# A change to a kernel

A Trainium2 kernel in raw Bass for eight cores. Each change is traced through the code before it is run; then its result is given, and at the end why.

## The inputs

From the reference program:

~~~python
D_MODEL = 1024
BATCH = 1
SEQ = 16384
DEPTH = 1
HEAD_DIM = 64
ATT_GROUPS = ((128, 1), (512, 4), (2048, 16))
HEADS_PER_GROUP = 4
N_ATT_HEADS = HEADS_PER_GROUP * len(ATT_GROUPS)
ATT_WIDTH = N_ATT_HEADS * HEAD_DIM
ATT_MERGED = HEADS_PER_GROUP * HEAD_DIM
BLK = 128
POOL_WINDOWS = (2, 4, 8, 16)
POOL_GROUP_WIDTH = 3 * D_MODEL // 16
POOL_WIDTH = POOL_GROUP_WIDTH * len(POOL_WINDOWS)
D_FF = 4 * D_MODEL
N_IN = 3 * ATT_WIDTH + POOL_WIDTH + 2 * D_MODEL
NORM_EPS = 1e-6
ALIBI_MAX_BIAS = 8.0
def setup_inputs(seed: int = 0) -> dict:
    key = jax.random.key(seed)
    ks = jax.random.split(key, 12)
    f32 = jnp.float32
    def nrm(k, shape, fan_in):
        return jax.random.normal(k, shape, f32) * (fan_in ** -0.5)
    def gain(k, shape):
        return 1.0 + 0.02 * jax.random.normal(k, shape, f32)
    return {
        "x": jax.random.normal(ks[0], (BATCH, SEQ, D_MODEL), f32),
        "norm_mix_g": gain(ks[1], (DEPTH, D_MODEL)),
        "w_in": nrm(ks[2], (DEPTH, D_MODEL, N_IN), D_MODEL),
        "w_att_out": nrm(ks[3], (DEPTH, ATT_MERGED, D_MODEL), ATT_MERGED),
        "w_pool_grp": nrm(ks[4], (DEPTH, len(POOL_WINDOWS), POOL_GROUP_WIDTH, POOL_GROUP_WIDTH),
                          POOL_GROUP_WIDTH),
        "pool_scale": 1.0 + 0.1 * jax.random.normal(ks[5], (DEPTH, POOL_WIDTH), f32),
        "w_pool_out": nrm(ks[6], (DEPTH, POOL_WIDTH, D_MODEL), POOL_WIDTH),
        "w_out": nrm(ks[7], (DEPTH, D_MODEL, D_MODEL), D_MODEL),
        "norm_mlp_g": gain(ks[8], (DEPTH, D_MODEL)),
        "w_mlp_in": nrm(ks[9], (DEPTH, D_MODEL, D_FF), D_MODEL),
        "w_mlp_out": nrm(ks[10], (DEPTH, D_FF, D_MODEL), D_FF),
        "norm_final_g": gain(ks[11], (D_MODEL,)),
    }
~~~

## The kernel

This version passes the check below. Parts that the changes do not touch are left out, as marked.

~~~python
from contextlib import ExitStack
import numpy as np
import concourse.bass as bass
import concourse.mybir as mybir
from concourse.bass_utils import run_bass_kernel_spmd
F32 = mybir.dt.float32
BF16 = mybir.dt.bfloat16
ALU = mybir.AluOpType
AF = mybir.ActivationFunctionType
NCORES = 8
TOK = 2048
KB = 1024
# ... lines 13 to 23 stand in the diff
AHEAD_SQ = 4
ALLB = (0, 1, 2, 3, 4, 5, 6, 7)
# ... lines 26 to 33 stand in the diff
    def __init__(self):
        self.fills = [0] * 8
        self.turn = {}
        self.at = {}
        self.by = {}
    def take(self, key, pool, by):
        i = self.turn.get(pool, 0)
        self.turn[pool] = i + 1
        b = pool[i % len(pool)]
        self.fills[b] += 1
        self.at[key] = (b, self.fills[b])
        self.by[key] = by
def blocks(gi):
# ... lines 47 to 53 stand in the diff
STAT_OF = {i: n for n, (lo, hi) in enumerate(X_STATS) for i in range(lo, hi)}
def chain_shape(key):
    kind = key[0]
    if kind in ("k", "q"):
        return 8, 512
    if kind == "tr":
# ... lines 60 to 71 left out
CH_PARTS = ([(0, 0, 0, 128)], [(0, 128, 0, 64), (1, 0, 64, 64)], [(1, 64, 0, 128)],
            [(2, 0, 0, 128)], [(2, 128, 0, 64), (3, 0, 64, 64)], [(3, 64, 0, 128)])
def maps(gi):
# ... lines 75 to 92 stand in the diff
        n = first + int((i - lo + 1) * step) - at
        out += [("tr", i)] + chains[at:at + 1] + [("hk", i)] + chains[at + 1:at + n]
# ... lines 95 to 124 stand in the diff
    d, nb = DIL[gi], blocks(gi)
    def part(r, j):
        lo, hi = max(j, 1), min(j + 1, nb)
        return r, j, lo, hi - lo + 1
# ... lines 129 to 136 left out
    if gi == 1:
        return [(2 * u + 1, [2 * u, 2 * u + 1]) for u in range(8)]
    return [(9 * p + 2 * q + 2, [9 * p + 2 * q + i for i in range(3)]) for p in range(2) for q in range(4)]
# ... lines 140 to 147 stand in the diff
        if (rr, jj) == (r, j):
            return o, lo
        o += 128 * n
    return None
def columns(gi, tile):
    return 128 * sum(n for _, _, _, n in TILES[gi][tile][1])
# ... lines 154 to 157 left out
    for key in BESIDE[gi]:
        n, w = chain_shape(key)
        at = 0
# ... lines 161 to 169 left out
def units_in(gi, slot):
    return [u for u, (last, _) in enumerate(UNITS[gi]) if last + LAG == slot]
def ended_in(gi, slot):
    return [key for key, _, end in PIECES[gi][slot] if end == chain_shape(key)[0]]
def out_tiles(gi, u):
    return [("pv", gi, u, 0)] if gi == 2 else [("pv", gi, u, hh) for hh in range(2)]
def plan_banks():
# ... lines 177 to 188 stand in the diff
                        by = "dve"
                    elif key[0] == "hk":
# ... lines 191 to 201 stand in the diff
                B.take((what, j, T), ALLB, "act" if what in ("ga", "gp") else "dve")
    for s in range(16):
        for half in range(2):
            B.take(("wo", s, half), ALLB, "dve")
        if s >= 2:
            B.take(("mtr", s - 2), ALLB, "act")
# ... lines 208 to 219 left out
def build():
# ... lines 221 to 234 left out
    pscale_d = dram("pscale", [96, 8])
# ... lines 236 to 242 left out
    with es:
        arena = es.enter_context(nc.sbuf_tensor("arena", [128, ARENA_KB * 256], F32))
        psf = [es.enter_context(nc.psum_tensor("psf%d" % i, [128, 512], F32)) for i in range(8)]
        def V(off_kb, nbytes, dt=F32, pat=None, **kw):
            off = int(off_kb * KB)
            assert off % 4 == 0 and nbytes % 4 == 0 and off + nbytes <= ARENA_KB * KB, (off, nbytes)
            a = arena[:, off // 4:(off + nbytes) // 4]
            if dt == BF16:
                a = a.bitcast(BF16)
            if pat:
                a = a.rearrange(pat, **kw)
            return a
# ... lines 255 to 258 left out
        pscale = small[:, 8:16]
        ss, rs, rstd = small[:, 16:53], small[:, 53:90], small[:, 90:127]
        ss2, ms2, r2 = small[:, 128:144], small[:, 144:160], small[:, 160:176]
        ss3, rs3, rstd3 = small[:, 176:192], small[:, 192:208], small[:, 208:224]
        uThl = V(53.25, 2 * KB, BF16, "p (k t) -> p k t", k=8)
# ... lines 264 to 302 stand in the diff
        H_AT = [176, 180, 189, 193, 197, 201] + list(range(56, 96, 4))
        hbuf = [V(o, 4 * KB) for o in H_AT]
        gmlp_b, gfin_b = V(136, 4 * KB), V(140, 4 * KB)
        hb = [V(128 + 2 * i, 2 * KB, BF16) for i in range(3)]
        junk_c = V(134, 2 * KB, BF16)
# ... lines 308 to 315 left out
        w_att_v = w_att.rearrange("(k p) n -> p k n", p=128)
# ... lines 317 to 321 left out
        B = plan_banks()
        at, by = B.at, B.by
        def sem(name):
            return es.enter_context(nc.semaphore(name))
        ps_full = [sem("ps_full%d" % i) for i in range(8)]
        ps_done = [sem("ps_done%d" % i) for i in range(8)]
        x_in = [sem("x_in%d" % i) for i in range(NX)]
        xh_in = [sem("xh_in%d" % i) for i in range(NXH)]
        h_in = [sem("h_in%d" % i) for i in range(16)]
        w_ready = [sem("w_ready%d" % i) for i in range(NSLOT)]
        d_ready = [[sem("d%d_ready%d" % (what + 1, i)) for i in range(3)] for what in range(2)]
        ident_in, hone_in, gmix_in, pscale_in = sem("ident_in"), sem("hone_in"), sem("gmix_in"), sem("pscale_in")
        btab_in = {gi: sem("btab_in%d" % gi) for gi in (2, 1, 0)}
        ptab_in, grp_in, wat_in, wo_in = sem("ptab_in"), sem("grp_in"), sem("wat_in"), sem("wo_in")
# ... lines 336 to 342 stand in the diff
        def loaded(e, name):
            i = W_ORDER.index(name)
            e.wait_ge(w_ready[i % NSLOT], 16 * (i // NSLOT + 1))
        def d_loaded(e, fg, what):
            e.wait_ge(d_ready[what][fg % 3], 16 * (fg // 3 + 1))
        def full(e, key):
            b, n = at[key]
            e.wait_ge(ps_full[b], n)
            return psf[b]
        def emptied(e, keys):
            last = {}
            for key in keys:
                b, n = at[key]
                last[b] = max(n, last.get(b, 0))
            for b, n in sorted(last.items()):
                e.wait_ge(ps_done[b], n)
        def claim(e, key):
            b, n = at[key]
            if n > 1:
                e.wait_ge(ps_done[b], n - 1)
# ... lines 363 to 370 left out
        def x_loaded(e, i):
            if i <= 16:
                e.wait_ge(x_in[i % NX], 16 * (i // NX + 1))
            else:
                e.wait_ge(xh_in[(i - 17) % NXH], 16 * ((i - 17) // NXH + 1))
        def key_tokens(gi, n):
            d = DIL[gi]
            t0 = (n // d - 1) * 128 * d + n % d
# ... lines 379 to 404 left out
        def pe_program(pe):
# ... lines 406 to 409 left out
            def chain(key, first, end):
# ... lines 411 to 414 left out
                ps = claim(pe, key) if first == 0 else psf[at[key][0]]
# ... lines 416 to 444 left out
                elif kind == "pz":
                    _, cb, b0, _ = key
# ... lines 447 to 459 left out
                elif kind == "wc":
# ... lines 461 to 463 left out
                    for i in range(first, end):
                        g, c0, row, rows = CH_PARTS[m][i // 2]
# ... lines 466 to 470 left out
                else:
                    _, ch, q0 = key
                    cb = ch // 2
# ... lines 474 to 476 left out
                    for i in range(first, end):
                        q, part = divmod(i, len(CH_PARTS[ch]))
                        bl = 1 + q0 * 4 + q
                        g, _, row, rows = CH_PARTS[ch][part]
# ... lines 481 to 494 left out
                    inst.then_inc(ps_full[at[key][0]], 1)
            pe.wait_ge(ident_in, 16)
            for key in INPUT:
# ... lines 498 to 504 stand in the diff
                    o = (r * blocks(gi) + m - 1) * 128
                    return slice(o, o + 128 * n)
                def product(key, h, tile, r, j, m, o, n, start, stop):
                    c, lo = part_at(gi, tile, r, j)
                    c += 128 * (m - lo)
                    pT = pTl[(t0 + 2 * tile + h % 2) % NPT]
                    return pe.matmul(psf[at[key][0]][:, o:o + 128 * n], lhsT=Vg[:, v_block(gi, r, j), V_COL[h]:V_COL[h] + 128],
                                     rhs=pT[:, c:c + 128 * n], start=start, stop=stop, skip_group_check=True)
                for slot in range(SLOTS[gi]):
                    if slot < len(TILES[gi]):
                        p, parts = TILES[gi][slot]
                        made(made_of(gi, slot))
                        ps = [claim(pe, ("s", gi, slot, hh)) for hh in range(2)]
                        o = 0
                        for i, (r, j, m, n) in enumerate(parts):
                            for hh in range(2):
                                rows = slice(64 * hh, 64 * hh + 64)
# ... lines 522 to 525 left out
                            o += 128 * n
                    for key, first, end in PIECES[gi][slot]:
                        chain(key, first, end)
# ... lines 529 to 537 stand in the diff
                        if gi == 2:
                            m, p = divmod(u, 2)
                            for hh in range(2):
# ... lines 541 to 558 left out
            pe.wait_ge(wat_in, 16)
            for j in range(8):
                jp = j // 2
# ... lines 562 to 566 left out
                for T in range(4):
# ... lines 568 to 570 left out
                    if j == 0 and T == 0:
                        pe.wait_ge(at_done, 16)
# ... lines 573 to 610 left out
        def targets(key):
# ... lines 612 to 631 left out
            if kind == "v":
                _, gi, n0, n1 = key
                b0 = v_block(gi, n0 % DIL[gi], n0 // DIL[gi])
                dst = Vb[gi][:, b0:b0 + n1 - n0, :].rearrange("p b (c x) -> p (b c) x", c=2)
                dst = dst.rearrange("p b (a n) -> p b a n", n=64)[:, :, 0:3:2, :]
                return [(dst, lambda ps: ps[:, :].rearrange("p (b a n) -> p b a n", a=2, n=64))]
            if kind == "pz":
                _, cb, b0, b1 = key
# ... lines 640 to 644 left out
            if kind == "pool":
                _, ch, q0 = key
                return [(pooled[:, ch, q0 * 512:(q0 + 1) * 512], w512)]
            if kind == "tr":
# ... lines 649 to 667 stand in the diff
                if key[0] == "gt":
                    act.wait_ge(pscale_in, 16)
                    for i in range(4):
                        g, kc = 2 * key[1] + i // 2, i % 2
                        inst = act.activation(out=grpT[0:96, g, kc, :], in_=ps[:, :].bitcast(BF16)[0:96, i * 192:(i + 1) * 192],
                                              func=AF.Copy, scale=pscale[0:96, 2 * g + kc:2 * g + kc + 1])
                else:
                    for dst, cut in targets(key):
                        if key[0] == "q":
                            inst = act.activation(out=dst, in_=cut(ps), func=AF.Copy, scale=0.125)
                        else:
                            inst = act.activation(out=dst, in_=cut(ps), func=AF.Copy)
                inst.then_inc(ps_done[at[key][0]], 1)
            def square(i):
# ... lines 682 to 688 stand in the diff
                    if i == 0:
                        act.wait_ge(eps_set, 1)
                    act.wait_ge(squared, i + 1)
                    act.activation(out=rs[:, lo:hi], in_=ss[:, lo:hi], func=AF.Ln, scale=1.0 / 1024.0, bias=eps_c).then_inc(logged, 1)
                    act.wait_ge(logged, n + 1)
                    act.activation(out=rstd[:, lo:hi], in_=rs[:, lo:hi], func=AF.Exp, scale=-0.5).then_inc(rstd_done, 1)
            for i in range(AHEAD_SQ):
                square(i)
            for key in INPUT:
                if key[0] == "tr":
                    if key[1] + AHEAD_SQ < 17:
# ... lines 700 to 731 stand in the diff
                    for key in ended_in(gi, slot):
                        if by[key] == "act":
                            chain_out(key)
                        if key[0] == "tr" and key[1] + 2 < 37:
                            square(key[1] + 2)
# ... lines 737 to 748 stand in the diff
                    j2, T2 = divmod(it - 2, 4)
                    emptied(act, [("at", j2, T2), ("po", j2, T2)])
                for i, what in enumerate(("ga", "gp")):
                    key = (what, j, T)
                    act.activation(out=sg[it % 2][i], in_=w512(full(act, key)), func=AF.Sigmoid).then_inc(ps_done[at[key][0]], 1)
            def turned_out(s):
                key = ("mtr", s)
                act.activation(out=mT[:, 0:8, s * 128:(s + 1) * 128],
                               in_=full(act, key)[:, :].bitcast(BF16)[:, 0:1024].rearrange("p (c t) -> p c t", c=8),
                               func=AF.Copy).then_inc(ps_done[at[key][0]], 1)
            for s in range(16):
# ... lines 760 to 764 left out
                act.activation(out=junk_c, in_=hbuf[s], func=AF.Square, accum_out=ss2[:, s:s + 1]).then_inc(squared2, 1)
            turned_out(14)
            turned_out(15)
            no = 0
            for fg in range(NFG):
                for a in range(4):
                    for b in range(4):
                        key = ("hid", fg, b, a) if fg == 0 else ("hid", fg, a, b)
                        ps = full(act, key)
                        if no >= 2:
                            emptied(act, [hid_order[no - 2]])
                        act.activation(out=rtmp[no % 2], in_=w512(ps), func=AF.Relu).then_inc(relu_done, 1)
                        no += 1
            for s in range(16):
# ... lines 779 to 783 left out
                act.activation(out=junk_c, in_=hbuf[s], func=AF.Square, accum_out=ss3[:, s:s + 1]).then_inc(squared3, 1)
# ... lines 785 to 788 left out
        def dve_program(dve):
            def chain_out(key):
                ps = full(dve, key)
                if key[0] == "gt":
                    dve.wait_ge(pscale_in, 16)
# ... lines 794 to 805 left out
                inst.then_inc(ps_done[at[key][0]], 1)
            def normed(i):
# ... lines 808 to 814 left out
                dve.scalar_tensor_tensor(out=xn(i), in0=xs(i), scalar=rstd[:, i:i + 1], in1=gmix_b,
                                         op0=ALU.mult, op1=ALU.mult).then_inc(xn_done, 1)
# ... lines 817 to 819 left out
                normed(i)
            for key in INPUT:
                if by[key] == "dve":
# ... lines 823 to 850 stand in the diff
                    for key in ended_in(gi, slot):
                        if by[key] == "dve":
                            chain_out(key)
# ... lines 854 to 872 stand in the diff
                s = sg[it % 2]
                if it >= 2:
                    dve.wait_ge(merged_done, it - 1)
                for i, (gate, what) in enumerate((("ga", "at"), ("gp", "po"))):
                    key = (what, j, T)
                    emptied(dve, [(gate, j, T)])
                    dve.tensor_tensor(out=s[2 + i], in0=w512(full(dve, key)), in1=s[i], op=ALU.mult).then_inc(ps_done[at[key][0]], 1)
                emptied(dve, [("at", j, T), ("po", j, T)])
                dve.tensor_tensor(out=mergedT[:, j, T * 512:(T + 1) * 512], in0=s[2], in1=s[3], op=ALU.add).then_inc(merged_done, 1)
            dve.wait_ge(gmlp_in, 16)
            for s in range(16):
                dve.wait_ge(h_in[s], 16)
                for half in range(2):
                    key = ("wo", s, half)
                    hs = slice(half * 512, (half + 1) * 512)
                    dve.tensor_tensor(out=hbuf[s][:, hs], in0=w512(full(dve, key)), in1=hbuf[s][:, hs],
                                      op=ALU.add).then_inc(ps_done[at[key][0]], 1)
# ... lines 890 to 892 left out
                dve.tensor_tensor(out=hb[s % 3], in0=hbuf[s], in1=gmlp_b, op=ALU.mult).then_inc(hb_done, 1)
            dve.wait_ge(squared2, 16)
            dve.tensor_scalar(out=ms2, in0=ss2, scalar1=1.0 / 1024.0, scalar2=1e-6, op0=ALU.mult, op1=ALU.add).then_inc(ms_done, 1)
            dve.wait_ge(ms_done, 1)
            dve.reciprocal(out=r2, in_=ms2).then_inc(r2_done, 1)
            no = 0
            for fg in range(-1, NFG):
                if fg + 1 < NFG:
                    for a in range(4):
                        for b in range(4):
                            fc, T = (b, a) if fg == -1 else (a, b)
                            key = ("hid", fg + 1, fc, T)
                            ps = full(dve, key)
                            dve.wait_ge(relu_done, no + 1)
                            dve.scalar_tensor_tensor(out=hidT[(fg + 1) % 2][:, fc, T * 512:(T + 1) * 512], in0=w512(ps), scalar=0.0,
                                                     in1=rtmp[no % 2], op0=ALU.max, op1=ALU.mult).then_inc(ps_done[at[key][0]], 1)
                            no += 1
                if 0 <= fg and fg != NFG - 2:
                    if fg == 0:
                        dve.wait_ge(r2_done, 1)
                    for s in range(16):
                        for half in range(2):
# ... lines 915 to 917 left out
                            emptied(dve, [before])
                            dve.scalar_tensor_tensor(out=hbuf[s][:, hs], in0=w512(full(dve, key)), scalar=r2[:, s:s + 1],
                                                     in1=hbuf[s][:, hs], op0=ALU.mult, op1=ALU.add).then_inc(ps_done[at[key][0]], 1)
# ... lines 921 to 932 stand in the diff
            dve.wait_ge(rooted3, s + 1)
            dve.reciprocal(out=rstd3[:, s:s + 1], in_=rs3[:, s:s + 1]).then_inc(inverted3, 1)
            dve.wait_ge(inverted3, s + 1)
            dve.scalar_tensor_tensor(out=hbuf[s], in0=hbuf[s], scalar=rstd3[:, s:s + 1], in1=gfin_b,
                                     op0=ALU.mult, op1=ALU.mult).then_inc(scaled, 1)
        def pool_program(pool):
            one2 = float(np.frombuffer(np.uint32(0x3F803F80).tobytes(), dtype=np.float32)[0])
            def weights(i):
                name = W_ORDER[i]
                if i >= NSLOT:
                    full(pool, W_LAST[W_ORDER[i - NSLOT]])
                if name[:2] == "po":
                    g = int(name[2])
                    pool.dma_start(out=w_at[name][0:96], in_=w_po_v[:, g]).then_inc(w_ready[i % NSLOT], 16)
                    return
                if name[:2] == "pz":
                    col = 2304 + 256 * int(name[2])
                elif name[0] == "g":
                    col = (3072 if name[:2] == "ga" else 4096) + 256 * int(name[2])
                else:
# ... lines 953 to 996 stand in the diff
                w1, w2 = w_d(fg)
                if fg == 0:
                    full(pool, ("gp", 5, 3))
                    full(pool, ("ga", 5, 3))
                elif fg < 3:
# ... lines 1002 to 1014 left out
        def sp_program(sp):
            def load_x(i):
                if i <= 16:
                    if i >= NX:
                        sp.wait_ge(xn_done, i - NX + 1)
                    arrived = x_in[i % NX]
                else:
                    if i >= 17 + NXH:
                        sp.wait_ge(xn_done, i - NXH + 1)
                    arrived = xh_in[(i - 17) % NXH]
                gi, r = X_TILES[i]
                if gi == "main":
                    rows = slice(2048 + r * 128, 2048 + (r + 1) * 128)
                else:
                    rows = slice(2048 - 128 * DIL[gi] + r, 2048, DIL[gi])
                sp.dma_start(out=xs(i), in_=xh[rows, :]).then_inc(arrived, 16)
            def load_btab(gi):
                sp.dma_start(out=btab[gi], in_=btab_d[:, gi * 1024:(gi + 1) * 1024].rearrange("p (h q) -> p h q", h=4)
                             ).then_inc(btab_in[gi], 16)
# ... lines 1034 to 1054 stand in the diff
            sp.dma_start(out=gmlp_b, in_=gmlp_d).then_inc(gmlp_in, 16)
            sp.dma_start(out=gfin_b, in_=gfin_d).then_inc(gfin_in, 16)
            for T in range(4):
                full(sp, ("po", 7, T))
            sp.wait_ge(merged_done, 32)
            for s in range(6, 16):
                sp.dma_start(out=hbuf[s], in_=xh[2048 + s * 128:2048 + (s + 1) * 128, :]).then_inc(h_in[s], 16)
            for s in range(16):
                sp.wait_ge(scaled, s + 1)
                sp.dma_start(out=y[s * 128:(s + 1) * 128, :], in_=hbuf[s]).then_inc(y_out, 16)
            sp.wait_ge(y_out, 16 * 16)
# ... lines 1066 to 1136 left out
~~~

## The check

Each version is built for the chip and then run in the instruction-level simulator with its race detector on. The run must end, and the outputs must be finite and agree with the reference within bounds. A version can fail by a data race, a semaphore race, a deadlock, NaN or inf, wrong values, a read of memory that it has not written, or a refusal by the build. The simulator fills memory that was never written with NaN and refuses most reads of bytes that still belong to an earlier tile.

## Change 1, to the kernel above

~~~diff
--- before.py
+++ after.py
@@ -13,11 +13,11 @@
 ARENA_KB = 207
 NEG = -30000.0
 DIL = (1, 4, 16)
+ORDER = (0, 2, 1)
 NFG = 8
 NX, NXH = 6, 2
 NXN, NXNH = 4, 2
 NUH = 2
-NST = 2
 NPT = 8
 LAG = 1
 AHEAD_STT = 3
@@ -26,8 +26,8 @@
 DENSEB = (5, 6, 7)
 SB = (0, 1, 2)
 PVB = (3, 4)
-W_ORDER = (["k0", "q0", "v0", "k1", "v1", "q1", "k2", "v2", "q2", "pz0", "pz1", "pz2"]
-           + ["po%d" % g for g in range(4)] + [w + str(jp) for jp in range(4) for w in ("ga", "gp")])
+W_ORDER = (["k0", "q0", "v0", "k2", "v2", "q2", "k1", "v1", "q1", "pz0"]
+           + ["po%d" % g for g in range(4)] + ["pz1", "pz2"] + [w + str(jp) for jp in range(4) for w in ("ga", "gp")])
 W_COL = {"q": 0, "k": 768, "v": 1536}
 NSLOT = 5
 class Banks:
@@ -47,7 +47,7 @@
     return 16 // DIL[gi]
 def v_pairs(gi, lo, hi):
     return [("v", gi, n, min(n + 2, hi)) for n in range(lo, hi, 2)]
-X_TILES = [("main", s) for s in range(16)] + [(gi, r) for gi in (0, 1, 2) for r in range(DIL[gi])]
+X_TILES = [("main", s) for s in range(16)] + [(gi, r) for gi in ORDER for r in range(DIL[gi])]
 N_MAIN = 16
 HALO = {t: i for i, t in enumerate(X_TILES)}
 X_STATS = [(0, 1), (1, 2), (2, 3), (3, 4)] + [(i, i + 2) for i in range(4, 16, 2)] + [(i, i + 1) for i in range(16, 37)]
@@ -75,18 +75,21 @@
     return ([("k", gi, c, T) for T in range(4) for c in range(2)] + v_pairs(gi, DIL[gi], 16 + DIL[gi])
             + [("q", gi, c, T) for c in range(2) for T in range(4)])
 def input_order():
-    out = [("tr", i) for i in range(4)]
-    for T in range(4):
-        chains = [("k", 0, 0, T), ("k", 0, 1, T), ("q", 0, 0, T), ("q", 0, 1, T)] + v_pairs(0, 4 * T + 1, 4 * T + 5)
-        for s, chain in enumerate(chains):
-            out.append(chain)
-            if s < 4 and T < 3:
-                out.append(("tr", 4 * T + 4 + s))
-            if T == 3 and s == 0:
-                out.append(("tr", 16))
-            if T == 3 and s == 2:
-                out.append(("hk", 16))
-    return out
+    def kq(w, T):
+        return [(w, 0, 0, T), (w, 0, 1, T)]
+    def v(T):
+        return v_pairs(0, 4 * T + 1, 4 * T + 5)
+    def tr(lo, hi):
+        return [("tr", i) for i in range(lo, hi)]
+    def beside(chains, tiles):
+        out = []
+        for i, chain in enumerate(chains):
+            out += [chain] + tiles[i:i + 1]
+        return out
+    return (tr(0, 4) + kq("k", 0) + tr(4, 8) + kq("k", 1)
+            + beside(kq("q", 0) + kq("q", 1) + v(0) + v(1), tr(8, 12))
+            + beside(kq("k", 2) + kq("q", 2) + v(2), tr(12, 16))
+            + beside(kq("k", 3) + kq("q", 3) + v(3), [("tr", 16)])[:4] + kq("q", 3)[1:] + [("hk", 16)] + v(3))
 def with_halo(chains, first, lo, hi, step):
     out, at = chains[:first], first
     for i in range(lo, hi):
@@ -95,30 +98,39 @@
         at += n
     return out + chains[at:]
 def pooling_maps():
-    def pz(cb):
-        return [("pz", cb, b, min(b + 2, 17)) for b in range(0, 17, 2)]
-    def means(cb):
-        return [("pool", ch, q0) for q0 in range(4) for ch in (2 * cb, 2 * cb + 1)]
     wc = [("wc", m, half) for m in range(6) for half in range(2)]
-    out = pz(0) + [("gt", 0), ("gt", 1)] + means(0) + pz(1)
-    last = means(1) + pz(2)
-    for i, key in enumerate(last):
-        out.append(key)
-        if i >= 4 and i - 4 < 12:
-            out.append(wc[i - 4])
-    return out + means(2)
-BESIDE = {0: with_halo(maps(1), 4, 17, 21, 4), 1: with_halo(maps(2), 1, 21, 37, 1.375), 2: pooling_maps()}
+    out, left = [], []
+    for cb in range(3):
+        pz = [("pz", cb, b, min(b + 2, 17)) for b in range(0, 17, 2)]
+        means = [("pool", ch, q0) for q0 in range(4) for ch in (2 * cb, 2 * cb + 1)]
+        for i, key in enumerate(pz):
+            out.append(key)
+            if cb == 0:
+                if i == 2:
+                    out += [("gt", 0), ("gt", 1)]
+                if i >= 4:
+                    out += wc[i - 4:i - 3]
+            elif 1 <= i <= 2:
+                out += left[i - 1:i] + wc[4 + i:5 + i] if cb == 1 else left[i - 1:i]
+            elif cb == 1:
+                out += wc[4 + i:5 + i]
+            if i >= 3:
+                out.append(means[i - 3])
+        left = means[6:]
+    return out + left
+BESIDE = {0: with_halo(maps(2), 5, 17, 27, 1.8), 2: with_halo(with_halo(maps(1), 1, 27, 33, 2), 19, 33, 37, 3), 1: pooling_maps()}
 W_OF = {"pz": lambda key: ["pz%d" % key[1]], "k": lambda key: ["k%d" % key[1]], "q": lambda key: ["q%d" % key[1]],
         "v": lambda key: ["v%d" % key[1]], "hk": lambda key: [w + str(X_TILES[key[1]][0]) for w in "kv"]}
 INPUT = input_order()
 W_LAST = {}
-for key in INPUT + BESIDE[0] + BESIDE[1] + BESIDE[2]:
+for key in INPUT + [key for gi in ORDER for key in BESIDE[gi]]:
     if key[0] in W_OF:
         for name in W_OF[key[0]](key):
             W_LAST[name] = key
 for g in range(4):
     W_LAST["po%d" % g] = ("wc", 2 if g < 2 else 5, 1)
 W_LAST["po0"], W_LAST["po2"] = ("wc", 1, 1), ("wc", 4, 1)
+assert len(set(BESIDE[1])) == 27 + 2 + 12 + 24
 for jp in range(4):
     W_LAST["ga%d" % jp], W_LAST["gp%d" % jp] = ("ga", 2 * jp + 1, 3), ("gp", 2 * jp + 1, 3)
 def score_tiles(gi):
@@ -140,8 +152,7 @@
 TILES = {gi: score_tiles(gi) for gi in (0, 1, 2)}
 UNITS = {gi: product_units(gi) for gi in (0, 1, 2)}
 SLOTS = {gi: len(TILES[gi]) + LAG for gi in (0, 1, 2)}
-FIRST = {0: 0, 1: len(TILES[0]), 2: len(TILES[0]) + len(TILES[1])}
-SLOT0 = {0: 0, 1: SLOTS[0], 2: SLOTS[0] + SLOTS[1]}
+FIRST = {gi: sum(len(TILES[g]) for g in ORDER[:ORDER.index(gi)]) for gi in ORDER}
 def part_at(gi, tile, r, j):
     o = 0
     for rr, jj, lo, n in TILES[gi][tile][1]:
@@ -177,12 +188,12 @@
     B = Banks()
     for key in INPUT:
         B.take(key, ALLB, "dve" if key[0] in ("tr", "v") else "act")
-    for gi in (0, 1, 2):
+    for gi in ORDER:
         n = 0
         for slot in range(SLOTS[gi]):
             if slot < len(TILES[gi]):
                 for hh in range(2):
-                    B.take(("s", gi, slot, hh), SB, "dve")
+                    B.take(("s", gi, slot, hh), SB, "act")
             for key, first, _ in PIECES[gi][slot]:
                 if first == 0:
                     if key[0] == "tr":
@@ -191,11 +202,11 @@
                         by = "act"
                     else:
                         n += 1
-                        by = ("dve" if n % 4 == 0 else "act") if gi == 1 else ("act" if n % 2 else "dve")
+                        by = ("dve" if n % 4 == 0 else "act") if gi == 2 else ("act" if n % 2 else "dve")
                     B.take(key, DENSEB, by)
             for u in units_in(gi, slot):
                 for key in out_tiles(gi, u):
-                    B.take(key, PVB, "act" if gi == 0 else "dve")
+                    B.take(key, PVB, "act" if gi == 0 and key[3] == 0 else "dve")
     for j in range(8):
         for T in range(4):
             for what in ("ga", "gp", "at", "po"):
@@ -264,39 +275,38 @@
         def ring(i, pat="p (k n) -> p k n", **kw):
             return V(32 + 4 * (i % NSLOT), 4 * KB, BF16, pat, **kw)
         w_at = {name: ring(i, k=2 if name[:2] == "po" else 8) for i, name in enumerate(W_ORDER)}
-        gmix_b = V(124, 4 * KB)
-        junk_a = V(98, 2 * KB, BF16)
-        uT_halo = [V(o, 2 * KB, BF16, "p (k t) -> p k t", k=8) for o in (191, 205)]
+        gmix_b = V(127, 4 * KB)
+        junk_a = V(124, 2 * KB, BF16)
+        uT_halo = [V(o, 2 * KB, BF16, "p (k t) -> p k t", k=8) for o in (193, 195)]
         def xs(i):
-            return V(144 + 4 * (i % NX), 4 * KB) if i <= 16 else V(64 + 4 * ((i - 17) % NXH), 4 * KB)
+            return V(144 + 4 * (i % NX), 4 * KB) if i <= 16 else V(184 + 4 * ((i - 17) % NXH), 4 * KB)
         def xn(i):
-            return V(168 + 2 * (i % NXN), 2 * KB, BF16) if i <= 16 else V((96, 142)[(i - 17) % NXNH], 2 * KB, BF16)
+            return V(168 + 2 * (i % NXN), 2 * KB, BF16) if i <= 16 else V((110, 205)[(i - 17) % NXNH], 2 * KB, BF16)
         def turned_in(i):
             if i < 16:
                 return uT[:, 0:8, i * 128:(i + 1) * 128]
             return uThl if i == 16 else uT_halo[(i - 17) % NUH]
-        q_at, k_at, v_at = {0: 72, 1: 56, 2: 88}, {0: 80, 1: 128, 2: 72}, {0: 100, 1: 176, 2: 100}
+        q_at, k_at, v_at = {0: 112, 1: 136, 2: 176}, {0: 135, 1: 80, 2: 94}, {0: 80, 1: 112, 2: 56}
         n_blk = {gi: (blocks(gi) + 1) * DIL[gi] for gi in (0, 1, 2)}
         Q = {gi: V(q_at[gi], 8 * KB, BF16, "p (c t) -> p c t", c=2) for gi in q_at}
         KT = {gi: V(k_at[gi], 512 * n_blk[gi], BF16, "p (r c j t) -> p r c j t", c=2, j=blocks(gi) + 1, t=128) for gi in k_at}
         Vb = {gi: V(v_at[gi], 768 * n_blk[gi], BF16, "p (b n) -> p b n", n=384) for gi in v_at}
         V_COL = (0, 64, 192, 256)
         def v_block(gi, r, j):
-            return (r // 8) * 16 + j * 8 + r % 8 if gi == 2 else j * DIL[gi] + r
-        sT = [V(193 + 2 * i, 2 * KB) for i in range(NST)]
+            return j * DIL[gi] + r
         pTl = [V(197 + i, KB, BF16) for i in range(NPT)]
         acc = V(144, 32 * KB, F32, "p (h t) -> p h t", h=4)
-        btab = {gi: V((113, 138, 124)[gi], 4 * KB, F32, "p (h q) -> p h q", h=4) for gi in (0, 1, 2)}
-        lnd, rcp = V(96, 2 * KB), V(98, 2 * KB)
+        btab = {gi: V((120, 90, 131)[gi], 4 * KB, F32, "p (h q) -> p h q", h=4) for gi in (0, 1, 2)}
+        lnd, rcp = V(188.5, 2 * KB), V(190.5, 2 * KB)
         aT = V(128, 8 * KB, BF16, "p (c t) -> p c t", c=2)
         pzk = V(176, 17 * 512, BF16, "p (b n) -> p b n", n=256)
-        grp = V(136, 3 * KB, BF16, "p (g k n) -> p g k n", g=4, k=2)
-        grpT = V(139, 3 * KB, BF16, "p (g k n) -> p g k n", g=4, k=2)
+        grp = V(94, 3 * KB, BF16, "p (g k n) -> p g k n", g=4, k=2)
+        grpT = V(97, 3 * KB, BF16, "p (g k n) -> p g k n", g=4, k=2)
         ptab = V(205, 2 * KB, BF16, "p (g r t) -> p g r t", g=4, r=2)
-        ptab0 = V(142, 1 * KB, BF16, "p (g t) -> p g t", g=4)
+        ptab0 = V(127, 1 * KB, BF16, "p (g t) -> p g t", g=4)
         Wc = V(100, 12 * KB, BF16, "p (m n) -> p m n", m=6)
         pooled = V(56, 24 * KB, BF16, "p (m t) -> p m t", m=6)
-        wat = V(185, 4 * KB, BF16, "p (k n) -> p k n", k=2)
+        wat = V(184.5, 4 * KB, BF16, "p (k n) -> p k n", k=2)
         mergedT = V(144, 32 * KB, BF16, "p (k t) -> p k t", k=8)
         sg = [[V(80 + 2 * (4 * i + j), 2 * KB) for j in range(4)] for i in range(2)]
         wo = V(112, 16 * KB, BF16, "p (k n) -> p k n", k=8)
@@ -336,7 +346,7 @@
         gmlp_in, gfin_in = sem("gmlp_in"), sem("gfin_in")
         eps_set, ones_set = sem("eps_set"), sem("ones_set")
         squared, logged, rstd_done, xn_done = sem("squared"), sem("logged"), sem("rstd_done"), sem("xn_done")
-        pt_done, ln_done, rcp_done, at_done = sem("pt_done"), sem("ln_done"), sem("rcp_done"), sem("at_done")
+        biased, ln_done, rcp_done, at_done = sem("biased"), sem("ln_done"), sem("rcp_done"), sem("at_done")
         merged_done, hb_done, squared2, ms_done, r2_done = sem("merged_done"), sem("hb_done"), sem("squared2"), sem("ms_done"), sem("r2_done")
         relu_done, squared3, rooted3, inverted3, scaled, y_out = (sem("relu_done"), sem("squared3"), sem("rooted3"),
                                                                   sem("inverted3"), sem("scaled"), sem("y_out"))
@@ -498,7 +508,7 @@
                 if key[0] in ("k", "q"):
                     made([("tr", 4 * key[3] + s) for s in range(4)])
                 chain(key, 0, chain_shape(key)[0])
-            for gi in (0, 1, 2):
+            for gi in ORDER:
                 K, Vg = KT[gi], Vb[gi]
                 t0 = 2 * FIRST[gi]
                 def columns_of(r, m, n):
@@ -529,9 +539,9 @@
                     for u in units_in(gi, slot):
                         last, tiles = UNITS[gi][u]
                         if u == 0:
-                            pe.wait_ge(ones_set, 2 * gi + 2)
+                            pe.wait_ge(ones_set, 2 * ORDER.index(gi) + 2)
                         made(values_of(gi, u))
-                        pe.wait_ge(pt_done, t0 + 2 * last + 2)
+                        emptied(pe, [("s", gi, t, hh) for t in tiles for hh in range(2)])
                         keys = out_tiles(gi, u)
                         for key in keys:
                             claim(pe, key)
@@ -649,19 +659,21 @@
                 return [(turned_in(key[1]), lambda ps: ps[:, :].bitcast(BF16)[:, 0:1024].rearrange("p (c t) -> p c t", c=8))]
             raise ValueError(key)
         def stage_begins(e, gi):
-            if gi:
-                for key in out_tiles(gi - 1, len(UNITS[gi - 1]) - 1):
+            if gi != ORDER[0]:
+                g = ORDER[ORDER.index(gi) - 1]
+                for key in out_tiles(g, len(UNITS[g]) - 1):
                     full(e, key)
-                emptied(e, [("s", gi - 1, len(TILES[gi - 1]) - 1, hh) for hh in range(2)])
+                emptied(e, [("s", g, len(TILES[g]) - 1, hh) for hh in range(2)])
         def last_reader(no):
-            gi = max(g for g in (0, 1, 2) if 2 * FIRST[g] <= no)
+            gi = [g for g in ORDER if 2 * FIRST[g] <= no][-1]
             slot, hh = divmod(no - 2 * FIRST[gi], 2)
             u = max(u for u, (_, tiles) in enumerate(UNITS[gi]) if slot in tiles)
             return out_tiles(gi, u)[0 if gi == 2 else hh]
-        def acc_of(m):
-            return acc.rearrange("p h (i r) -> p h r i", r=16)[:, :, 2 * m:2 * m + 2, :]
-        def by_two(t):
-            return t.rearrange("p (h r i) -> p h r i", h=2, r=2)
+        def class_of(t, gi, r):
+            d = DIL[gi]
+            return t[..., r:r + (2048 // d - 1) * d + 1:d]
+        def two_classes(t, m):
+            return t.rearrange("p h (i r) -> p h r i", r=16)[:, :, 2 * m:2 * m + 2, :]
         def act_program(act):
             def chain_out(key):
                 ps = full(act, key)
@@ -682,7 +694,9 @@
                 x_loaded(act, i)
                 if i:
                     act.wait_ge(squared, i)
-                act.activation(out=junk_a, in_=xs(i), func=AF.Square, accum_out=ss[:, i:i + 1]).then_inc(squared, 1)
+                if i >= 17 + NXNH:
+                    full(act, ("tr", i - NXNH))
+                act.activation(out=junk_a if i <= 16 else xn(i), in_=xs(i), func=AF.Square, accum_out=ss[:, i:i + 1]).then_inc(squared, 1)
                 n = STAT_OF[i]
                 lo, hi = X_STATS[n]
                 if i == hi - 1:
@@ -700,32 +714,35 @@
                         square(key[1] + AHEAD_SQ)
                 elif by[key] == "act":
                     chain_out(key)
-            def reciprocal_of(m):
-                emptied(act, out_tiles(2, 2 * m + 1))
+            def reciprocal_of(u):
+                r, p = divmod(u, 2)
+                emptied(act, out_tiles(1, u))
                 for hh, den in enumerate((slice(64, 128), slice(0, 64))):
-                    n = 2 * m + hh
-                    if m:
+                    n = 2 * u + hh
+                    if u:
                         act.wait_ge(rcp_done, n - 1)
-                    act.activation(out=by_two(lnd)[den], in_=acc_of(m)[den, hh:4:2], func=AF.Ln).then_inc(ln_done, 1)
+                    act.activation(out=lnd[den, :], in_=class_of(acc[den, 2 * p + hh, :], 1, r), func=AF.Ln).then_inc(ln_done, 1)
                 for hh, den in enumerate((slice(64, 128), slice(0, 64))):
-                    n = 2 * m + hh
+                    n = 2 * u + hh
                     num = slice(64 * hh, 64 * hh + 64)
                     act.wait_ge(ln_done, n + 1)
-                    if m:
+                    if u:
                         act.wait_ge(at_done, n - 1)
                     act.activation(out=rcp[num, :], in_=lnd[den, :], func=AF.Exp, scale=-1.0).then_inc(rcp_done, 1)
             act.wait_ge(xn_done, 17)
-            for gi in (0, 1, 2):
+            for gi in ORDER:
                 t0 = 2 * FIRST[gi]
                 stage_begins(act, gi)
                 for slot in range(SLOTS[gi]):
                     for hh in range(2 if slot < len(TILES[gi]) else 0):
                         no = t0 + 2 * slot + hh
                         n = columns(gi, slot)
-                        emptied(act, [("s", gi, slot, hh)])
+                        key = ("s", gi, slot, hh)
                         if no >= NPT:
                             full(act, last_reader(no - NPT))
-                        act.activation(out=pTl[no % NPT][:, 0:n], in_=sT[no % NST][:, 0:n], func=AF.Exp).then_inc(pt_done, 1)
+                        act.wait_ge(biased, no + 1)
+                        act.activation(out=pTl[no % NPT][:, 0:n], in_=psf[at[key][0]][:, 0:n],
+                                       func=AF.Exp).then_inc(ps_done[at[key][0]], 1)
                     if gi == 0 and slot == 0:
                         square(17)
                         square(18)
@@ -737,12 +754,11 @@
                     for u in units_in(gi, slot):
                         if gi == 0:
                             p, q4 = divmod(u, 4)
-                            for hh in range(2):
-                                key = ("pv", 0, u, hh)
-                                act.activation(out=acc[:, 2 * p + hh, q4 * 512:(q4 + 1) * 512], in_=full(act, key)[:, :],
-                                               func=AF.Copy).then_inc(ps_done[at[key][0]], 1)
-                        if gi == 2 and u % 2:
-                            reciprocal_of(u // 2)
+                            key = ("pv", 0, u, 0)
+                            act.activation(out=acc[:, 2 * p, q4 * 512:(q4 + 1) * 512], in_=full(act, key)[:, :],
+                                           func=AF.Copy).then_inc(ps_done[at[key][0]], 1)
+                        if gi == 1:
+                            reciprocal_of(u)
             for it in range(32):
                 j, T = divmod(it, 4)
                 if it >= 2:
@@ -823,28 +839,24 @@
                     chain_out(key)
                 if key[0] == "tr" and key[1] + AHEAD_STT < 17:
                     normed(key[1] + AHEAD_STT)
-            for gi in (0, 1, 2):
+            for gi in ORDER:
                 t0 = 2 * FIRST[gi]
                 stage_begins(dve, gi)
                 dve.wait_ge(btab_in[gi], 16)
                 for slot in range(SLOTS[gi]):
                     for hh in range(2 if slot < len(TILES[gi]) else 0):
                         p, parts = TILES[gi][slot]
-                        no = t0 + 2 * slot + hh
-                        key = ("s", gi, slot, hh)
-                        ps = full(dve, key)
-                        if no >= NST:
-                            dve.wait_ge(pt_done, no - NST + 1)
+                        ps = full(dve, ("s", gi, slot, hh))
                         tab = btab[gi][:, 2 * p + hh, :]
-                        to = sT[no % NST]
                         if columns(gi, slot) == 512:
-                            dve.tensor_tensor(out=to.rearrange("p (a n) -> p a n", a=2), in0=ps[:, :].rearrange("p (a n) -> p a n", a=2),
-                                              in1=tab.unsqueeze(1).broadcast_to([128, 2, 256]), op=ALU.add).then_inc(ps_done[at[key][0]], 1)
+                            halves = ps[:, :].rearrange("p (a n) -> p a n", a=2)
+                            dve.tensor_tensor(out=halves, in0=halves, in1=tab.unsqueeze(1).broadcast_to([128, 2, 256]),
+                                              op=ALU.add).then_inc(biased, 1)
                         elif columns(gi, slot) == 384:
-                            dve.tensor_tensor(out=to[:, 0:128], in0=ps[:, 0:128], in1=tab[:, 128:256], op=ALU.add)
-                            dve.tensor_tensor(out=to[:, 128:384], in0=ps[:, 128:384], in1=tab, op=ALU.add).then_inc(ps_done[at[key][0]], 1)
+                            dve.tensor_tensor(out=ps[:, 0:128], in0=ps[:, 0:128], in1=tab[:, 128:256], op=ALU.add)
+                            dve.tensor_tensor(out=ps[:, 128:384], in0=ps[:, 128:384], in1=tab, op=ALU.add).then_inc(biased, 1)
                         else:
-                            dve.tensor_tensor(out=to[:, 0:128], in0=ps[:, 0:128], in1=tab[:, 0:128], op=ALU.add).then_inc(ps_done[at[key][0]], 1)
+                            dve.tensor_tensor(out=ps[:, 0:128], in0=ps[:, 0:128], in1=tab[:, 0:128], op=ALU.add).then_inc(biased, 1)
                     if gi == 0 and slot == 0:
                         normed(17)
                         normed(18)
@@ -854,19 +866,25 @@
                         if key[0] == "tr" and key[1] + 2 < 37:
                             normed(key[1] + 2)
                     for u in units_in(gi, slot):
-                        if gi == 1:
+                        if gi == 0:
+                            p, q4 = divmod(u, 4)
+                            key = ("pv", 0, u, 1)
+                            dve.tensor_copy(out=acc[:, 2 * p + 1, q4 * 512:(q4 + 1) * 512],
+                                            in_=full(dve, key)[:, :]).then_inc(ps_done[at[key][0]], 1)
+                        elif gi == 2:
+                            m, p = divmod(u, 2)
+                            key = ("pv", 2, u, 0)
+                            dst = two_classes(acc, m)[:, 2 * p:2 * p + 2]
+                            dve.tensor_tensor(out=dst, in0=full(dve, key)[:, 0:512].rearrange("p (h r i) -> p h r i", h=2, r=2),
+                                              in1=dst, op=ALU.add).then_inc(ps_done[at[key][0]], 1)
+                        else:
                             r, p = divmod(u, 2)
                             for hh in range(2):
                                 key = ("pv", 1, u, hh)
-                                dst = acc[:, 2 * p + hh, r:r + 511 * 4 + 1:4]
+                                dst = class_of(acc[:, 2 * p + hh, :], 1, r)
                                 dve.tensor_tensor(out=dst, in0=full(dve, key)[:, 0:512], in1=dst, op=ALU.add).then_inc(ps_done[at[key][0]], 1)
-                        if gi == 2:
-                            m, p = divmod(u, 2)
-                            key = ("pv", 2, u, 0)
-                            dst = acc_of(m)[:, 2 * p:2 * p + 2]
-                            dve.tensor_tensor(out=dst, in0=by_two(full(dve, key)[:, 0:512]), in1=dst, op=ALU.add).then_inc(ps_done[at[key][0]], 1)
-                            if p and m:
-                                quotients(dve, m - 1)
+                            if u:
+                                quotients(dve, u - 1)
             quotients(dve, 7)
             for it in range(32):
                 j, T = divmod(it, 4)
@@ -921,12 +939,13 @@
                         if fg == NFG - 1 and s:
                             final(dve, s - 1)
             final(dve, 15)
-        def quotients(dve, m):
+        def quotients(dve, u):
+            r, p = divmod(u, 2)
             for hh in range(2):
                 rows = slice(64 * hh, 64 * hh + 64)
-                dst = aT.rearrange("p c (i r) -> p c r i", r=16)[rows, :, 2 * m:2 * m + 2, :]
-                dve.wait_ge(rcp_done, 2 * m + hh + 1)
-                dve.tensor_tensor(out=dst, in0=acc_of(m)[rows, hh:4:2], in1=by_two(rcp)[rows], op=ALU.mult).then_inc(at_done, 1)
+                dve.wait_ge(rcp_done, 2 * u + hh + 1)
+                dve.tensor_tensor(out=class_of(aT[rows, p, :], 1, r), in0=class_of(acc[rows, 2 * p + hh, :], 1, r), in1=rcp[rows, :],
+                                  op=ALU.mult).then_inc(at_done, 1)
         def final(dve, s):
             if s == 0:
                 dve.wait_ge(gfin_in, 16)
@@ -953,44 +972,50 @@
                     col = W_COL[name[0]] + 256 * int(name[1])
                 pool.dma_start(out=w_at[name], in_=w_in_v[:, :, col:col + 256]).then_inc(w_ready[i % NSLOT], 16)
             def set_ones(gi):
-                if gi:
-                    pool.wait_ge(ones_set, 2 * gi)
+                n = ORDER.index(gi)
+                if n:
+                    pool.wait_ge(ones_set, 2 * n)
                 words = V(v_at[gi], 768 * n_blk[gi], F32, "p (b c x) -> p b c x", c=2, x=96)
                 pool.memset(words.rearrange("p b c x -> p (b c) x")[:, :, 32:64], one2).then_inc(ones_set, 1)
-                pool.wait_ge(ones_set, 2 * gi + 1)
-                if gi == 2:
-                    ones = Vb[2].rearrange("p (f j r) n -> p f j r n", f=2, j=2)[:, :, 0, :, :]
-                    ones = ones.rearrange("p f r (c x) -> p f (r c) x", c=2)[:, :, :, 64:128]
-                else:
-                    ones = Vb[gi][:, 0:DIL[gi], :].rearrange("p b (c x) -> p (b c) x", c=2)[:, :, 64:128]
+                pool.wait_ge(ones_set, 2 * n + 1)
+                ones = Vb[gi][:, 0:DIL[gi], :].rearrange("p b (c x) -> p (b c) x", c=2)[:, :, 64:128]
                 pool.tensor_scalar(out=ones, in0=ones, scalar1=hone, scalar2=None, op0=ALU.mult).then_inc(ones_set, 1)
+            def group_done(gi):
+                for hh in range(2):
+                    emptied(pool, [("s", gi, len(TILES[gi]) - 1, hh)])
+                for key in out_tiles(gi, len(UNITS[gi]) - 1):
+                    full(pool, key)
             pool.dma_start(out=ident_b, in_=ident_d).then_inc(ident_in, 16)
-            for i in range(3):
-                weights(i)
+            weights(0)
+            pool.wait_ge(xn_done, 4)
+            weights(1)
+            weights(2)
             pool.wait_ge(hone_in, 16)
             set_ones(0)
+            set_ones(2)
+            full(pool, ("tr", 12))
+            for i in range(3, 5):
+                weights(i)
+            full(pool, ("hk", 18))
+            weights(5)
+            full(pool, ("hk", 22))
+            for i in range(6, 8):
+                weights(i)
+            group_done(0)
             set_ones(1)
-            full(pool, ("tr", 10))
-            for i in range(3, 8):
+            for i in range(8, 13):
                 weights(i)
-            full(pool, ("pv", 0, 7, 0))
-            full(pool, ("pv", 0, 7, 1))
-            emptied(pool, [("s", 0, len(TILES[0]) - 1, hh) for hh in range(2)])
-            set_ones(2)
-            weights(8)
-            weights(9)
-            full(pool, ("pv", 1, 7, 0))
-            full(pool, ("pv", 1, 7, 1))
-            emptied(pool, [("s", 1, len(TILES[1]) - 1, hh) for hh in range(2)])
+            group_done(2)
+            pool.wait_ge(xn_done, 37)
+            full(pool, ("hk", 36))
             pool.dma_start(out=grp[0:96], in_=w_grp_v).then_inc(grp_in, 16)
+            weights(13)
             pool.dma_start(out=ptab, in_=ptab_d.rearrange("p (g r t) -> p g r t", g=4, r=2)).then_inc(ptab_in, 16)
             pool.dma_start(out=ptab0, in_=ptab0_d.rearrange("p (g t) -> p g t", g=4)).then_inc(ptab_in, 16)
-            for i in range(10, 12):
+            pool.dma_start(out=wat, in_=w_att_v).then_inc(wat_in, 16)
+            for i in range(14, len(W_ORDER)):
                 weights(i)
-            pool.dma_start(out=wat, in_=w_att_v).then_inc(wat_in, 16)
-            for i in range(12, len(W_ORDER)):
-                weights(i)
-                if W_ORDER[i] == "gp0":
+                if W_ORDER[i] == "gp1":
                     pool.wait_ge(at_done, 16)
                     pool.dma_start(out=wo, in_=w_out_v).then_inc(wo_in, 16)
             for fg in range(NFG):
@@ -1034,21 +1059,23 @@
             load_x(0)
             load_x(1)
             sp.dma_start(out=gmix_b, in_=gmix_d).then_inc(gmix_in, 16)
-            for i in range(2, 5):
-                load_x(i)
+            load_x(2)
+            load_x(3)
             sp.dma_start(out=hone, in_=hone_d).then_inc(hone_in, 16)
-            for i in range(5, 17):
+            for i in range(4, 19):
                 load_x(i)
             load_btab(0)
-            for i in range(17, 19):
+            load_btab(2)
+            sp.dma_start(out=pscale[0:96, :], in_=pscale_d).then_inc(pscale_in, 16)
+            for i in range(19, 29):
                 load_x(i)
+            for key in out_tiles(0, 7):
+                full(sp, key)
             load_btab(1)
-            sp.dma_start(out=pscale[0:96, :], in_=pscale_d).then_inc(pscale_in, 16)
-            for i in range(19, 37):
+            for i in range(29, 37):
                 load_x(i)
-            sp.wait_ge(xn_done, 37)
-            load_btab(2)
-            for key in [("pool", ch, 3) for ch in range(6)] + [("pv", 2, 15, 0)] + [("wc", m, 1) for m in range(6)]:
+            sp.wait_ge(at_done, 16)
+            for key in [("pool", ch, 3) for ch in range(6)] + [("wc", m, 1) for m in range(6)] + [("ga", 1, 0)]:
                 full(sp, key)
             for s in range(6):
                 sp.dma_start(out=hbuf[s], in_=xh[2048 + s * 128:2048 + (s + 1) * 128, :]).then_inc(h_in[s], 16)
~~~

### Trace

1. The diff, in order.
 - Constants: `ORDER = (0, 2, 1)`; `NST` goes; `W_ORDER` puts group 2's weights before group 1's and the `po` weights before `pz1`, `pz2`.
 - `X_TILES` follows `ORDER`: tile 16 is group 0, 17 to 32 are group 2, 33 to 36 are group 1.
 - `input_order`, `pooling_maps` and `BESIDE` are rewritten, with `BESIDE[2]` calling `with_halo` twice.
 - `FIRST` follows `ORDER`; `SLOT0` goes.
 - `plan_banks`: scores are emptied by ACT, group 0's products half by ACT and half by DVE.
 - Arena offsets move for gmix_b, junk_a, Q, KT, Vb, btab, halo xs/xn/uT, lnd/rcp, grp, grpT, ptab0, wat; sT goes.
 - `pt_done` becomes `biased`; DVE adds the bias in PSUM in place; ACT exponentiates from PSUM.
 - `square` writes its discarded output into `xn(i)` for halos.
 - Quotients move from group 2's class pairs to group 1's units.
 - Pool and SP load orders change.

2. Scores. DVE adds with `out=ps[...]` and `.then_inc(biased, 1)`; ACT does `act.wait_ge(biased, no + 1)`, then reads PSUM and increments `ps_done`. Can PE refill the bank under ACT? `claim` waits on `ps_done`, which only ACT now increments for "s". For 384 columns the first add has no increment, but the second follows on the same FIFO engine and carries it. A VectorE fp32 write into PSUM with one PSUM input is legal by the Trainium skill's PSUM page. PE's product waits `emptied(... ("s", gi, t, hh))`, so pTl is written. This closes.

3. Space, stage 0, in KB. V2 56-80, V0 80-92.75, K2 94-110, xn halo 110-112 and 205-207, Q0 112-120, btab0 120-124, junk_a 124-126, gmix 127-131, btab2 131-135, K0 135-143.5, acc 144-176, Q2 176-184, xs halo 184-192, uT_halo 193-197, pTl 197-205. They are disjoint.
 Stage 2: K1 80-90 and btab1 90-94 fall on V0, Q1 136-144 on K0, V1 112-127 on Q0, btab0 and junk_a. The writers wait: `stage_begins` for ACT and DVE, `full(sp, key)` over `out_tiles(0, 7)` before `load_btab(1)`, and `group_done(0)` before `set_ones(1)`.
 Stage 1: pooled, Wc, grp and grpT reuse V2 and K2 after `group_done(2)` or `stage_begins`; ptab0 at 127 reuses gmix after `pool.wait_ge(xn_done, 37)`. These close.

4. `ones_set`: group 0 raises it to 2, group 2 to 4, group 1 to 6. PE waits `2 * ORDER.index(gi) + 2`, that is 2, 4, 6. Agrees.

5. `with_halo` by hand. It starts with `chains[:first]`. Each i adds `[("tr", i)] + chains[at:at + 1] + [("hk", i)] + chains[at + 1:at + n]`.
 `BESIDE[0]`: first 5, i 17 to 26, step 1.8, over 24 chains of group 2. The tiles come out in ascending order.
 `BESIDE[2]`, inner call: first 1, i 27 to 32, step 2, over c0 to c23. n is 2 each time, so index 0 is c0 and each tile takes four entries: tr27 c1 hk27 c2 at 1-4, tile 28 at 5-8, 29 at 9-12, 30 at 13-16, 31 at 17-20 (tr31 c9 hk31 c10), 32 at 21-24 (tr32 c11 hk32 c12), then c13 onward from 25.

6. Outer call: first 19, i 33 to 36, step 3, on that list. `chains[:19]` ends with index 17, tr31, and 18, c9. It cuts inside tile 31, before tile 32.
 i = 33: n = 19 + 3 - 19 = 3, giving tr33, hk31, hk33, c10, tr32; at = 22.
 i = 34: tr34, c11, hk34, hk32, c12; at = 25.
 The order is therefore ... tr31, c9, tr33, hk31, hk33, c10, tr32, tr34, c11, hk34, hk32 ... Tile 33 comes ahead of tile 32. Does any consumer require ascending tiles?

7. First, the two-slot uT_halo. tr31 and tr33 both land in slot 0 (14 % 2 and 16 % 2), and hk31 comes after tr33. Whether DVE's copy-out of tr33 waits for hk31 is in left-out lines 794 to 805, so it is not settled. If it waits, PE can still run hk31, since tr31 is already out; nothing blocks there.

8. Next, the ACT statistics. ACT runs, per ended key, `if key[0] == "tr" and key[1] + 2 < 37: square(key[1] + 2)`. Inside `square`: `act.wait_ge(squared, i)` before the instruction whose `.then_inc(squared, 1)` is the only increment of that semaphore in the printed lines.
 First trips: squares 0 to 3 ahead, then tr0 to tr12 of `INPUT` give 4 to 16, in order, then 17 and 18 at slot 0. Each finds `squared` equal to i after its predecessor.
 Middle: tr17 gives 19, tr26 gives 28, and in stage 2 tr27 gives 29, tr30 gives 32, tr31 gives 33. Squares 0 to 33 are done, so `squared` = 34.
 Next ended "tr" is tr33: it calls square(35), which waits for `squared` >= 35. Square(34) belongs to tr32, later in ACT's own stream.

9. Can something else supply the 35th increment, or can ACT pass tr33 without calling? Keys ended in one slot come from `PIECES[gi][slot]`, cut by lines partly left out, but consumed with `for key, first, end`. Pieces that kept the `BESIDE` order leave tr33 before tr32, whether in one slot or two. The condition 35 < 37 holds. ACT executes in order, so square(34) cannot start. ACT stops.

10. Does everything up to that point run? SP loads x33 after `xn_done` >= 32 and x35 after `xn_done` >= 34, both reached without square(34). In the added `full(act, ("tr", i - NXNH))`, square(35) asks for tr33, whose xn(33) came from tr31's step; PE can issue it. Even if one of these stuck, the result would also be a stop.
 With ACT halted, no later score is exponentiated, `ps_done` for "s" banks stops, PE stops at a claim, DVE's `normed(35)` gets no rstd, and Pool and SP wait behind them.

11. Remaining places. ACT's halo square writes xn(i), then DVE overwrites it after the rstd chain; the tr wait protects the previous reader. Weights: q1 takes k2's slot and waits for hk32, the last k2 reader; it is needed only by the q chains that follow. `reciprocal_of(u)` and `quotients(u - 1)` alternate on `rcp_done` and `at_done`, with 16 in total matching `at_done` 16. wo at 112-128 waits `at_done` 16, which follows all V1 and ptab0 reads in PE order. lnd and rcp at 188.5-192.5 come after the last halo xs read. No further fault.

12. Weighing. The certain fault is the nested `with_halo` cutting at 19: ACT waits for `squared` 35 when it can only be 34, on every schedule. A possible overwrite of uT_halo slot 0 in step 7 hangs on unseen lines, and a guard there is likely. Raw semaphore waits are not shown to be refused by the build, so the forecast is a hang during group 2's stage.

Verdict before the run: it deadlocks (chance of passing: 4 in 100).

### Result

The version deadlocked.

~~~text
DeadlockException: Deadlock detected!
simulate(): machine quiescent with 5 timeline(s) still parked — deadlock:
  Core 0: ACT waits for an instruction of its own.
  Core 0: ACT is stuck at I-8047 (EventSemaphore, just before kernel.py:699): squared (Sem166) is 34 and must be >= 35. ACT I-8049 (Activation, kernel.py:699) would add 1, but comes 2 instructions after this wait, on the same engine; 2 more instructions would add to it.
  Core 0: PL is stuck at I-11484 (EventSemaphore, just before kernel.py:973): ps_full7 (Sem107) is 27 and must be >= 29. PE I-2057 (Matmult, kernel.py:503) would add 1, but comes 19 instructions after I-2038, where PE is stuck; 94 more instructions would add to it.
  Core 0: DVE is stuck at I-9576 (EventSemaphore, just before kernel.py:831): rstd_done (Sem168) is 28 and must be >= 30. ACT I-8053 (Activation, kernel.py:708) would add 1, but comes 6 instructions after I-8047, where ACT is stuck; 2 more instructions would add to it.
  Core 0: SP is stuck at I-11635 (EventSemaphore, just before kernel.py:1055): xn_done (Sem169) is 34 and must be >= 35. DVE I-9579 (TensorScalarPtr, kernel.py:831) would add 1, but comes 3 instructions after I-9576, where DVE is stuck; 2 more instructions would add to it.
  Core 0: PE is stuck at I-2038 (EventSemaphore, just before kernel.py:503): ps_done6 (Sem114) is 26 and must be >= 27. ACT I-8056 (Activation, kernel.py:691) would add 1, but comes 9 instructions after I-8047, where ACT is stuck; 95 more instructions would add to it.
~~~

## Trying a fix

Steps 6 and 8 found this fault: ACT needs `squared` 35, has 34, and its missing increment comes two instructions later. The literal 19 in `BESIDE[2]` cuts inside tile 31. The outer call must start at 25, where tiles 27 to 32 are complete; neither `BESIDE[0]` nor `INPUT` has this slip.

~~~diff
--- before.py
+++ after.py
@@ -119,5 +119,5 @@
         left = means[6:]
     return out + left
-BESIDE = {0: with_halo(maps(2), 5, 17, 27, 1.8), 2: with_halo(with_halo(maps(1), 1, 27, 33, 2), 19, 33, 37, 3), 1: pooling_maps()}
+BESIDE = {0: with_halo(maps(2), 5, 17, 27, 1.8), 2: with_halo(with_halo(maps(1), 1, 27, 33, 2), 25, 33, 37, 2.75), 1: pooling_maps()}
 W_OF = {"pz": lambda key: ["pz%d" % key[1]], "k": lambda key: ["k%d" % key[1]], "q": lambda key: ["q%d" % key[1]],
         "v": lambda key: ["v%d" % key[1]], "hk": lambda key: [w + str(X_TILES[key[1]][0]) for w in "kv"]}
~~~

The prefix of 25 keys ends with c12. Step 2.75 gives the four tiles 2, 3, 3 and 3 of the eleven remaining chains, so none is lost and tiles ascend. hk32 comes earlier, before the q chains whose weight waits for it. The main risk is the last stage, which this run never reached: its `pz` chains now overlap earlier means, and their guard stands in left-out lines. A pass is more likely than not. Chance of passing: 76 in 100.

The patched version deadlocked.

~~~text
DeadlockException: Deadlock detected!
simulate(): machine quiescent with 5 timeline(s) still parked — deadlock:
  Core 0: DVE waits for PE, PE waits for ACT, ACT waits for DVE.
  Core 0: DVE is stuck at I-9727 (EventSemaphore, just before kernel.py:821): ps_full5 (Sem105) is 41 and must be >= 43. PE I-2900 (Matmult, kernel.py:479) would add 1, but comes 3 instructions after I-2897, where PE is stuck; 81 more instructions would add to it.
  Core 0: PE is stuck at I-2897 (EventSemaphore, just before kernel.py:479): ps_done5 (Sem113) is 41 and must be >= 42. ACT I-8253 (Activation, kernel.py:691) would add 1, but comes 10 instructions after I-8243, where ACT is stuck; 81 more instructions would add to it.
[cut]
~~~

### A second try, on top of the first

The first fault is gone; one it hid now shows in group 1's stage. In `pooling_maps`, cb 0 with i = 8 emits wc[4], ("wc", 2, 0). For cb 1 with i = 0, `elif cb == 1` emits wc[4] again. The assertion compares a set, so it misses the duplicate. Bank 5 had 35 fills before this list; the copies, at indices 20 and 23, take fills 42 and 43, and the second `B.take` overwrites `at[key]` with 43. At the first copy PE's claim therefore asks `ps_done5` for 42, while DVE's emptying asks `ps_full5` for 43; both stand at 41. ACT's own line is cut. A repair must emit each wc key once: wc[5] starts at i = 1, so i = 0 must emit none.

~~~diff
--- before.py
+++ after.py
@@ -113,5 +113,5 @@
             elif 1 <= i <= 2:
                 out += left[i - 1:i] + wc[4 + i:5 + i] if cb == 1 else left[i - 1:i]
-            elif cb == 1:
+            elif cb == 1 and i:
                 out += wc[4 + i:5 + i]
             if i >= 3:
~~~

With i = 0 excluded, cb 0 gives wc[0] to wc[4] and cb 1 gives wc[5] to wc[11], so the list has 65 distinct keys and every claim and emptying names its own fill. Bank assignments and emptying engines after that point shift consistently. The remaining risk is the copy of pz for the next cb: two means of the previous cb come after it, and a guard in left-out lines might wait for them too early. Chance of passing: 77 in 100.

The patched version passed the check.

The pass confirms both hunks together; the first alone removed the `squared` deadlock. It was not run on a chip. The patch cures both faults: its first hunk reorders the keys, its second drops the repeated one, and it adds no wait and gives up no part of the change. "Its missing increment comes two instructions later" is not exact: the increment two instructions after the wait, I-8049, is that of square(35) itself, and the 35th increment has to come from square(34), which ACT calls only after the key tr32. "The outer call must start at 25" is false: tr32 stands at index 21, so a cut from 22 on also keeps the "tr" keys ascending. The assertion on `len(set(BESIDE[1]))` still hides duplicates and should compare the list's length too.

## Why change 1 failed

The rule comes from the code: `act.wait_ge(squared, i)` counts in tile order, so each "tr" key must end after the one numbered below it. Before the change `BESIDE[0]` and `BESIDE[1]` each went through `with_halo` once, which keeps tiles ascending. A chip's ACT would stall too, since its queue is strict FIFO by the Trainium skill's PSUM page.

The second rule is that `at` holds one bank and fill per key, so a key may be taken only once. The old `pooling_maps` drew its "wc" keys with one running index, `wc[i - 4]`, which cannot repeat an entry.

The trace in hindsight. Steps 6, 8 and 9 decided the first stop; their 33 before 32 and 34 against 35 recount correctly.

Step 10 implies that PE stops at the claim of an "s" bank, which is not the path taken: PE stopped on `ps_done6`, a `DENSEB` bank, awaiting an ACT chain-out.

Step 11's "No further fault" is false, as the second run showed: the trace took `pooling_maps` as a rewrite and never wrote out its order, where the duplicate stands. The patched version's `elif cb == 1 and i:` removes it.

Steps 7 and 9 leaned on left-out lines; the result settles step 9, while step 7's guard is still not shown, although the patched version passed.

To carry over. When insertion lists are nested, write out the merged order by index and check that the keys whose order a counter such as `squared` depends on still ascend. A cut after the inner list's last "tr" key ensures this, even inside a group; a cut between whole groups ahead of that key does not. Do the same for every rewritten list whose keys index a dictionary: compare its length, not only its set, with the expected count.
